# A change to a kernel

A Trainium2 kernel in raw Bass. Each change is traced through the code before it is run; then its result is given, and at the end why.

## The inputs

From the reference program:

~~~python
D_MODEL = 1024
BATCH = 1
SEQ = 256
DEPTH = 2
N_MIXERS = 2
N_POOL_GROUPS = 4
POOL_GROUP = D_MODEL // N_POOL_GROUPS
POOL_WINDOWS = (2, 4, 8, 16)
N_HEADS = 16
QK_NOPE = 64
QK_ROPE = 32
V_HEAD = 64
Q_LORA = D_MODEL // 4
KV_LORA = D_MODEL // 8
ROPE_THETA = 10000.0
D_FF = 11 * D_MODEL // 4
Q_BLOCK = 128
EPS = 1e-6
N_MOD = 9
N_POOL_LAYERS = (DEPTH + 1) // 2
N_MLA_LAYERS = DEPTH // 2
ATTN_SCALE = (QK_NOPE + QK_ROPE) ** -0.5
DEPTH_2 = 1
CONV_DIM = 512
CONV_WIDTH = 3
NSA_HEADS = 8
NSA_KV_GROUPS = 2
NSA_HPG = NSA_HEADS // NSA_KV_GROUPS
NSA_HEAD_DIM = 64
NSA_DIM = NSA_HEADS * NSA_HEAD_DIM
CMP_LEN = 32
CMP_STRIDE = 16
CMP_HIDDEN = 256
SLC_LEN = 64
SLC_TOPN = 8
SLC_FORCE_BONUS = 1e6
WINDOW = 512
NSA_QBLOCK = 64
GDN_HEADS = 4
GDN_HEAD_DIM = 128
GDN_DIM = GDN_HEADS * GDN_HEAD_DIM
GDN_CONV = 4
GDN_CHUNK = 64
N_BRANCH = 3
BRANCH_DIM = 512
D_IN = 3 * CONV_DIM + NSA_DIM + 6 * NSA_KV_GROUPS * NSA_HEAD_DIM + 3 * NSA_HEADS + 4 * GDN_DIM + 2 * GDN_HEADS
def setup_inputs(seed=0):
    out = dict(first_inputs(seed))
    for name, value in second_inputs(seed + 1).items():
        if name != "x":
            out[name + "_2"] = value
    return out
def setup_inputs(seed=0):
    import zlib
    import numpy as np
    out = dict(_drawn_inputs(seed))
    spreads = {}
    factors = {'pool_b': 3.349,
     'mla_q_norm': 4.126,
     'norm_mix_2': 5.455,
     'nsa_qk_gain_2': 57.127,
     'cmp_pe_2': 64.0,
     'gdn_a_log_2': 3.159,
     'gdn_out_gain_2': 64.0,
     'b_gate_2': 24.499,
     'norm_ffn_2': 19.041,
     'b_router_group_2': 26.766,
     'b_router_expert_2': 57.524,
     'cmp_w1_2': 3.42,
     'cmp_w2_2': 3.11}
    for name, (base, spread) in spreads.items():
        noise = np.random.default_rng([zlib.crc32(name.encode()), seed]).standard_normal(out[name].shape)
        drawn = base * np.exp(spread * noise) if base else spread * noise
        out[name] = __import__('jax').numpy.asarray(drawn.astype(out[name].dtype))
    for name, factor in factors.items():
        out[name] = (out[name] * factor).astype(out[name].dtype)
    return out
~~~

## The kernel

This version passes the check below. Parts that the changes do not touch are left out, as marked.

~~~python
from contextlib import ExitStack
import concourse.bass as bass
from concourse import mybir
F32 = mybir.dt.float32
F32R = mybir.dt.float32r
ALU = mybir.AluOpType
ACT = mybir.ActivationFunctionType
AX = mybir.AxisListType
P = 128
S = 256
D = 1024
KT = D // P
TT = S // P
# ... lines 14 to 19 left out
NF = 2816 // P
# ... lines 21 to 26 left out
E = 32
FE = 4
NP = E // 2
CAP = 64
ADA = [6, 18, 18, 6]
# ... lines 32 to 34 left out
BASE = {}
# ... lines 36 to 53 left out
def build(nc, stream, cols_d, ident_d, x_d, masks_d, out_d):
    ctx = ExitStack()
    with ctx:
        def sb(name, shape):
            return ctx.enter_context(nc.sbuf_tensor(name, shape, F32))
        names = {}
        def sem(name):
            if name not in names:
                names[name] = ctx.enter_context(nc.semaphore(name))
            return names[name]
# ... lines 64 to 66 left out
        H = sb("H", [P, KT, S])
        mem_at = nc.sbuf_base
        mem = sb("mem", [P, 26, 1024])
# ... lines 70 to 78 left out
        sg = sb("sg", [P, 2, S])
        eps = sb("eps", [P, 1])
        st = sb("st", [P, 512])
        psA = ctx.enter_context(nc.psum_tensor("psA", [P, 4, 512], F32))
        psG = ctx.enter_context(nc.psum_tensor("psG", [P, 2, 512], F32))
        psS = ctx.enter_context(nc.psum_tensor("psS", [P, 2, 512], F32))
        ident, ones, before = cst[:, 0:P], cst[:, P:2 * P], cst[:, 2 * P:3 * P]
        iota = cst[:, 3 * P:3 * P + CAP]
        fold = cst[:, 3 * P + CAP:3 * P + CAP + 32]
        band_w2 = cst[:, 3 * P + CAP + 32:4 * P + CAP + 32]
        def blk(i, n=1):
            return mem[:, i:i + n, :].rearrange("p a b -> p (a b)")
        def tiles(i, n=1, w=S):
            return blk(i, n).rearrange("p (t s) -> p t s", s=w)
# ... lines 93 to 97 left out
        Y, SQ = tiles(0, 2), tiles(2, 2)
        AHEAD = (1, 2, 3)
        LATE_AT = (4, 7, 10, 13, 23)
        ADW = blk(23, 2)[:, 0:12 * P].rearrange("p (m n) -> p m n", m=12)
        ADN = blk(25)[:, 0:6 * P].rearrange("p (m n) -> p m n", m=6)
        ADR = blk(23)
        ADRW, ADRN = blk(24)[:, 512:1024], blk(25)[:, 768:1024]
        parts = nc.alloc_sbuf_tensor_at("parts", [P, 26, 1024], F32R, offset=mem_at)
        def part(i, n=1):
            return parts[:, i:i + n, :].rearrange("p a b -> p (a b)")
        def tiles_r(a):
            return a.rearrange("p (t s) -> p t s", s=S)
        WG = [part(4 + 4 * b, 4).rearrange("p (h n) -> p h n", h=2) for b in range(2)]
        WD = [part(12 + 2 * b, 2).rearrange("p (h n) -> p h n", h=2) for b in range(3)]
        HP = part(18, 4).rearrange("p (h k s) -> p h k s", h=2, k=KT)
        U = blk(18, 2).rearrange("p (g t c) -> p g t c", g=4, t=TT)
        PBS, PSM = st[:, 472:480], st[:, 480:488]
        def band(g, t):
# ... lines 116 to 119 left out
            at = 2048 + sum((P + (1 << i)) + (P - 1 + (1 << i) if i else 0) for i in range(g)) + (P + half if t else 0)
            return chunk(BASE["pool"], at, at + b - a), a, b
        HY = part(0, 4).rearrange("p (h k s) -> p h k s", h=2, k=KT)
        WS = [part(i, 2).rearrange("p (h n) -> p h n", h=2) for i in (4, 6, 8)]
        AP = part(22).rearrange("p (b h s) -> p b h s", b=2, h=2)
        chunk_used, h_ready, x_ready = sem("chunk_used"), sem("h_ready"), sem("x_ready")
        full = [sem(f"chunk_full{j}") for j in range(RING)]
        def arrived(eng, n, i=0):
            if isinstance(i, int):
# ... lines 129 to 153 left out
        def _(sp):
# ... lines 155 to 168 left out
            with sp.Fori(2, BASE["moe"] // RING) as r:
                i = r * RING
                for j in range(RING):
                    sp.wait_ge(chunk_used, i + (j + 1 - RING))
                    sp.dma_start(ring[:, j, :], stream[bass.ds(i + j, 1), :, :].rearrange("o p n -> (o p) n")).then_inc(full[j], 16)
# ... lines 174 to 177 left out
            def late(r, p, i):
                n = NCHUNK + LATE * p + i
                src = stream[n, :, :] if isinstance(r, int) else \
                    stream[bass.ds(r * (6 * LATE) + n, 1), :, :].rearrange("o p n -> (o p) n")
                sp.dma_start(blk(LATE_AT[i], 3), src).then_inc(sem(f"late_{i}"), 16)
            def in_ring(r, n):
                src = stream[n, :, :] if isinstance(r, int) else \
                    stream[bass.ds(r * (6 * n_ring) + n, 1), :, :].rearrange("o p n -> (o p) n")
# ... lines 186 to 210 left out
        CQN, QH, KH = tiles(5), tiles(6, 4), tiles(10, 4)
        VH = blk(14, 2).rearrange("p (t c) -> p t c", t=TT)
        PB, PTB = tiles(16, 2, 512), tiles(18, 2, 512)
        MO = tiles(20, 2)
        LSQ, KR, RT = tiles(22)[:, 0:3], tiles(4)[:, 0], tiles(4)[:, 1]
        HB = H[:, 4:8, :]
        hparts = nc.alloc_sbuf_tensor_at("hparts", [P, 2, 1024], F32R, offset=h_at)
        UQ, UKV, UZ = tiles(11), tiles(17), tiles(22)
        UK = H[:, 0:4, :]
        CV = [tiles(11), tiles(10), tiles(12)]
        CT, CX, CC, CY = act[:, 0], act[:, 1], sg[:, 0], sg[:, 1]
# ... lines 222 to 224 left out
        HID = sg[:, 1, 0:120].rearrange("p (y m g c) -> p y m g c", y=2, m=2, g=2)
        VG = blk(13)[:, 0:512].rearrange("p (y t c) -> p y t c", y=2, t=TT)
        VGC = blk(13)[0:NCMP, 512:768].rearrange("p (g c) -> p g c", g=2)
        KGC = blk(13)[:, 768:768 + 2 * NCMP].rearrange("p (g c) -> p g c", g=2)
        NPB = [blk(b) for b in (12, 14)]
        NPTB = [blk(b) for b in (21, 22)]
        GT = st[:, 0:64].rearrange("p (t c) -> p t c", t=TT)
        GATE = st[:, 64:64 + 48].rearrange("p (t c) -> p t c", t=TT)
# ... lines 233 to 245 left out
        def per_unit(t, n):
            return t[:, n * GH:(n + 1) * GH][:, :, None].to_broadcast([P, GH, P])
        def units(b):
            return blk(b).rearrange("p (u s) -> p u s", u=NU)
# ... lines 250 to 255 left out
        GSQ = tiles(20, 2)
        KX, VB = units(20), H[:, 0:4, :].rearrange("p t s -> p (t s)").rearrange("p (u s) -> p u s", u=NU)
        WT, UU = blk(13)[:, 0:512].rearrange("p (h s) -> p h s", h=GH), units(15)
        SST = blk(16)[:, 0:512].rearrange("p (h s) -> p h s", h=GH)
        VNEW = blk(16)[:, 512:1024].rearrange("p (h s) -> p h s", h=GH)
        OT = blk(12).rearrange("p (h n s) -> p h n s", h=GH, n=2)
        OSQ, YG = H[:, 0:4, :], tiles(21)
        NQSQ, NKSQ = tiles(21), HB[:, 0:2, :]
        MK = blk(24, 2)
        BM = [(tiles_r(part(23)), tiles_r(part(19))), (tiles_r(part(25)), tiles_r(hparts[:, 1, :])),
              (tiles_r(part(15)), tiles_r(part(16)))]
        def gate_tile(r, m, n=1):
            b = ((10, 20), (23, 19), (10, 20))[r][m // 4]
            return blk(b)[:, (m % 4) * S:(m % 4 + n) * S]
        def merged(m, n=1):
            if m < 4:
                return blk(18)[:, m * S:(m + n) * S]
            return H[:, m - 4:m - 4 + n, :].rearrange("p t s -> p (t s)")
        GDN_TILE = {0: 4, 1: 5, 2: 6, 3: 7, 6: 0, 7: 1, 8: 2, 9: 3, 12: 8, 13: 9, 14: 10, 15: 11}
        def kind(s):
            if s < 40:
                return "in", 0, 0
            for a, n, what, r in ((40, 8, "gate", 0), (48, 4, "branch", 0), (52, 8, "gate", 2),
                                  (60, 4, "branch", 2), (64, 8, "gate", 1), (72, 4, "branch", 1)):
# ... lines 280 to 292 left out
        def slot_out(s):
            b, a, n = slot_bank(s)
            return psG[:, b, a:a + n]
        EVAC, _n = {}, {"u_dve": 0, "u_act": 0}
        for _s in range(NFILL):
            _k = kind(_s)[0]
            _e = "u_dve" if _k == "branch" or (_k == "in" and (_s in GDN_TILE or 20 <= _s < 32)) else "u_act"
            if _e == "u_dve" or _k == "gate" or _s % 2 == 1:
# ... lines 301 to 308 left out
        GD = {n: i + 1 for i, n in enumerate(
            ["z", "g", "gc", "diff", "decl", "nr", "kq", "er", "kx", "vb", "lt", "att", "sst", "vn", "orr",
             "yg"])}
        SP_ = {n: i + 1 for i, n in enumerate(["cmp1", "fold", "w2", "sums", "vturn", "qrow", "krow"])}
        SA = {n: i + 1 for i, n in enumerate(["hpart", "qsq", "hid", "ksq", "kcsq", "root"])}
        SD = {n: i + 1 for i, n in enumerate(["bl", "kvc", "rr", "vg", "uq", "ready"])}
# ... lines 315 to 329 stand in the diff
        def _(pe):
            def mm(out, lhsT, rhs, start, stop):
                return nc.tensor.matmul(out, lhsT, rhs, start=start, stop=stop, skip_group_check=True)
            pe.wait_ge(sem("cst_in"), 16)
            def ada(g0, wide, g):
                pe.wait_ge(sem("ada_step"), g * 16 + (16 * (g0 - 1) + (8 if wide else 16)))
# ... lines 336 to 340 left out
            def ada_columns(g0, wide, g):
# ... lines 342 to 344 left out
                out = psS[:, 1, bass.ds(g * 18 + m0, n)].rearrange("p (i c) -> p c i", c=per)
                for m in range(per):
                    last = mm(out[:, m, :], (ADRW if wide else ADRN)[0:96, m * P:(m + 1) * P], ident[0:96, 0:96:32],
                              start=True, stop=True)
                last.then_inc(sem("ada_col"), 1)
            def idle(n, w=S):
                for _ in range(n):
                    mm(psG[:, 1, 0:w], ones, cst[:, 0:w], start=True, stop=True)
            def row(at, k, rhs, start, stop):
                return mm(at, silc[:, k:k + 1].to_broadcast([P, 32]), rhs, start=start, stop=stop)
            def first_ada(j):
# ... lines 356 to 364 left out
                else:
                    for q, k in enumerate(range(6) if j == 4 else (6, 7)):
                        for i in range(2):
                            a, at = (2 * q + i) * S, 32 * (2 * (k % 2) + i)
                            last = row(psA[at:at + 32, 1, 0:S], k, chunk(j, a, a + S), k < 2, k >= KT - 2)
# ... lines 370 to 377 left out
            def turn_ada(wide):
                pe.wait_ge(sem("ada_row"), 1 if wide else 2)
                for m in range(4 if wide else 2):
                    if wide:
                        last = nc.tensor.transpose(psG[:, 0, m * 96:(m + 1) * 96], ADR[0:96, m * P:(m + 1) * P],
                                                   ident[0:96, 0:96])
                    else:
                        last = nc.tensor.transpose(psA[:, 3, m * P:(m + 1) * P], ADR[:, 512 + m * P:512 + (m + 1) * P],
                                                   ident)
# ... lines 387 to 398 left out
            def spread(n, post):
                if n or post:
                    idle(4 if n == 1 and post else 3, P)
                pe.wait_ge(sem("norm_inv"), norm_at(n, post) + 1)
                for g in range(4):
                    last = mm(norm_rows(post)[:, 64 * g:64 * g + 64], ident[:, 32 * g:32 * g + 1].to_broadcast([P, P]),
                              RC, start=(g == 0), stop=True)
                last.then_inc(sem("norm_row"), 1)
            def pre_sums(n):
                for k in range(KT):
                    if k % 2 == 0:
                        if n and k < 6:
                            idle(1 if k else 9, P)
# ... lines 412 to 414 left out
            def pre_norm(n):
                pre_sums(n)
                spread(n, False)
                idle(2 if n in (6, 7) else 4, P)
# ... lines 419 to 427 left out
            def ffn(t0, nf, layer, na=0, g0=0):
                def gate_up(i, f):
# ... lines 430 to 433 left out
                    for u in range(2):
                        out = psG[:, t % 2, u * S:(u + 1) * S]
# ... lines 436 to 453 left out
                def first_gate_up():
                    w = WG[0]
                    def term(u, g, h, k):
                        return mm(psG[:, t0 % 2, u * S:(u + 1) * S], w[:, g, u * SLOT + k * P:u * SLOT + (k + 1) * P],
# ... lines 458 to 539 left out
            def pool():
                c = BASE["pool"]
                arrived(pe, c)
                def mapped(g):
                    for k in range(2):
                        pe.wait_ge(h_ready, 8 + 2 * g + k + 1)
                        a = (2 * g + k) * S
                        for u in range(TT):
                            last = mm(psG[:, g % 2, u * S:(u + 1) * S], H[:, 2 * g + k, u * P:(u + 1) * P],
                                      chunk(c, a, a + S), start=(k == 0 and u == 0), stop=(k == 1))
                    last.then_inc(sem("pool_map"), 1)
                def mixed(g):
                    pe.wait_ge(sem("pool_u_ac" if g % 2 else "pool_u_ve"), g // 2 + 1)
                    for d in range(2):
                        for u in range(TT):
# ... lines 555 to 692 left out
            def hybrid():
# ... lines 694 to 834 left out
                def transpose_inverse(y):
                    for i in range(4):
                        last = nc.tensor.transpose(psA[:, y, i * P:(i + 1) * P], TM[:, 4 * y + i, :], ident)
# ... lines 838 to 946 left out
                for y in range(2):
                    for t in range(TT):
                        last = nc.tensor.transpose(psA[:, 3, (y * TT + t) * P:(y * TT + t + 1) * P],
                                                   UKV[:, 2 * y + 1, t * P:(t + 1) * P], ident)
                s_step("vturn", last)
                fill(44)
                def halves(b, a, t):
                    for e in range(2):
                        last = mm(b[64 * e:64 * e + 64, a:a + S], ident[0:12, 2 * t + e:2 * t + e + 1].to_broadcast([12, 64]),
                                  sg[0:12, 0, :], start=True, stop=True)
# ... lines 957 to 980 left out
                def turn(p):
# ... lines 982 to 985 left out
                    for g in range(2):
                        a = 384 * g
                        if y == 0:
                            for i in range(TT):
                                last = nc.tensor.transpose(psS[0:NCMP, g, i * P:(i + 1) * P],
                                                           NPB[p % 2][:, a + i * NCMP:a + (i + 1) * NCMP], ident)
                        else:
                            for j, o in enumerate((S, 0, P)):
                                last = nc.tensor.transpose(psS[:, g, j * P:(j + 1) * P],
                                                           NPB[p % 2][:, a + o:a + o + P], ident)
                    last.then_inc(sem("nsa_tr"), 1)
                def product(p):
# ... lines 998 to 1004 left out
                    if y == 0:
                        for g in range(2):
                            last = mm(psG[64 * g:64 * g + 64, 1, 0:S], VGC[:, g, 64 * g:64 * g + 64],
                                      src[0:NCMP, 384 * g:384 * g + S], start=True, stop=False)
                    else:
                        for kt, (o, w) in enumerate(((0, S), (P, P))):
                            for g in range(2):
                                a = 384 * g + S * kt
                                last = mm(psG[64 * g:64 * g + 64, 1, o:S], VG[:, y - 1, kt, 64 * g:64 * g + 64],
# ... lines 1014 to 1038 left out
                        last = mm(psA[:, m // 2, (m % 2) * S:(m % 2 + 1) * S],
                                  chunk(cc, s * SLOT + k * P, s * SLOT + k * P + P), merged(k),
                                  start=(m % 2 == 0 and k == 0), stop=(k == KT - 1))
                    if s == 2:
                        last.then_inc(chunk_used, 1)
                last.then_inc(sem("hyb_acc"), 1)
# ... lines 1045 to 1052 stand in the diff
                    last = mm(psS[r:r + 36, 0, 0:S], chunk(c, a, a + 36), H[:, k, :], start=(k < 2), stop=(k >= KT - 2))
                    if k % 2 == 1 and k < KT - 1:
                        token(0, k - 1)
# ... lines 1056 to 1062 stand in the diff
                pe.wait_ge(sem("rt_lgy"), 1)
                for t in range(TT):
                    out = psS[:, 0, S + t * 36:S + (t + 1) * 36]
                    last = mm(out, LGX[0:100, t * P:(t + 1) * P], FO[0:100, :], start=True, stop=True)
                last.then_inc(sem("rt_lgt"), 1)
# ... lines 1068 to 1080 stand in the diff
                gather_half(0, 0, 1)
            def gather_half(r, p, b):
# ... lines 1083 to 1091 stand in the diff
                return chunk(c + g // 6, a, a + n)
            def pair_half(r, p, g, a=0, n=512):
                if g < 48 - 6 * LATE:
                    return half(BASE["moe"] + (8 - LATE) * p, g, a, n)
                a += (g % 6) * 512
                return blk(LATE_AT[(g - 48 + 6 * LATE) // 6], 3)[:, a:a + n]
            def half_arrived(r, p, g):
                if g < 48 - 6 * LATE:
                    arrived(pe, BASE["moe"] + (8 - LATE) * p + g // 6, r * (6 * (8 - LATE)))
                else:
                    pe.wait_ge(sem(f"late_{g // 6 - 8 + LATE}"), r * (6 * 16) + 16 * (p + 1))
            def half_used(ins):
                ins.then_inc(chunk_used, 1)
# ... lines 1105 to 1115 stand in the diff
                    for u in range(2):
                        if u == 1:
                            pe.wait_ge(sem("sp_stout"), r * 6 + (p + 1))
                        for k in range(KT):
                            for e in range(2):
                                g = (u * KT + k) * 2 + e
                                if g % 6 == 0:
                                    half_arrived(r, p, g)
                                last = mm(psS[64 * e:64 * e + 64, u, :], XE[:, k, e * CAP:(e + 1) * CAP],
# ... lines 1125 to 1128 left out
                def turn(r, p):
                    pe.wait_ge(sem("sp_act"), r * 6 + (p + 1))
                    for f in range(FE):
                        last = nc.tensor.transpose(psS[:, 0, f * P:(f + 1) * P], HACT[:, f * P:(f + 1) * P], ident)
                    last.then_inc(sem("sp_ht"), 1)
                def down(r, p):
                    pe.wait_ge(sem("sp_htout"), r * 6 + (p + 1))
                    for h in range(2):
                        if p < NP - 1 or not isinstance(r, int):
                            pe.wait_ge(sem("sp_xe"), r * 12 + (2 * (p + 1) + h + 1))
                        for f in range(FE):
                            for e in range(2):
                                g = 2 * 2 * KT + (h * FE + f) * 2 + e
                                if g % 6 == 0:
                                    half_arrived(r, p, g)
                                last = mm(psG[64 * e:64 * e + 64, h, :], HT[:, f, e * CAP:(e + 1) * CAP],
                                          pair_half(r, p, g), start=(f == 0), stop=(f == FE - 1))
# ... lines 1146 to 1149 left out
                def scatter(r, p, final=False):
                    pe.wait_ge(sem("sp_ys"), r * 12 + 2 * (p + 1))
                    first = isinstance(r, int) and p == 0
                    for m in range(KT):
                        for h in (1, 0):
                            last = mm(psA[:, m // 2, (m % 2) * S:(m % 2 + 1) * S], YS[:, h, m * P:(m + 1) * P],
                                      SELT[:, p % 2, :], start=(first and m % 2 == 0 and h == 1),
# ... lines 1157 to 1159 left out
                def step(r, p):
                    gate_up(r, p)
                    if p or not isinstance(r, int):
                        scatter(r, p - 1)
                    turn(r, p)
                    if not isinstance(r, int) or p < NP - 1:
# ... lines 1166 to 1179 left out
            def dense():
                t0 = 4 * NF
                pe.wait_ge(sem("rt_gate"), 1)
                for t in range(TT):
                    last = nc.tensor.transpose(psS[0:E, 1, t * P:(t + 1) * P], ROUTE[:, t * E:(t + 1) * E], ident)
                last.then_inc(sem("dn_tr"), 1)
                pe.wait_ge(sem("dn_gt"), 1)
                for j in range(NP):
                    if j >= 2:
                        pe.wait_ge(sem("dn_bc"), j - 1)
                    for i in range(2):
                        e = 2 * j + i
                        last = mm(psG[:, j % 2, i * S:(i + 1) * S], ident[0:E, e:e + 1].to_broadcast([E, P]),
                                  rstd[0:E, :], start=(i == 0), stop=True)
                    last.then_inc(sem("dn_ps"), 1)
                pe.wait_ge(sem("dn_bc"), NP)
                def step(r, p):
# ... lines 1197 to 1199 left out
                    for j in range(8):
                        e, f = divmod(j, FE)
                        pe.wait_ge(sem("act_ready"), r * 48 + (n + j - 1))
                        for u in range(2):
                            for k in range(KT):
                                last = mm(psG[:, j % 2, u * S:(u + 1) * S],
                                          pair_half(r, p, (u * KT + k) * 2 + e, f * P, P), H[:, k, :],
# ... lines 1207 to 1210 left out
                    for h in range(2):
                        for f in range(FE):
                            for e in range(2):
                                g = 2 * 2 * KT + (h * FE + f) * 2 + e
                                if g % 6 == 0:
                                    half_arrived(r, p, g)
                                for m in range(4 * h, 4 * h + 4):
                                    first = isinstance(r, int) and p == 0 and e == f == 0 and m % 2 == 0
                                    last = mm(psA[:, m // 2, (m % 2) * S:(m % 2 + 1) * S],
                                              pair_half(r, p, g, (m % 4) * P, P), HD[:, e * FE + f, :],
                                              start=first, stop=(e == 1 and f == FE - 1))
# ... lines 1222 to 1234 left out
            idle(10)
            for j in range(4):
                first_ada(j)
                if j < 2:
                    idle(3)
                if j == 2:
                    pre_sums(0)
                    idle(2)
# ... lines 1243 to 1246 left out
            idle(1)
# ... lines 1248 to 1271 left out
            with pe.If(n <= CAP):
# ... lines 1273 to 1277 left out
        def _(ac):
            A = nc.scalar.activation
            ch = Chain(ac, "act_step")
            def root(dst, ps, scale):
                A(dst, ps, ACT.Sqrt, bias=eps[:, 0:1], scale=scale).then_inc(sem("root_ready"), 1)
# ... lines 1283 to 1288 left out
            def norm_root(post):
                A(RC, psS[:, 0 if post else 1, 0:64], ACT.Sqrt, bias=eps[:, 0:1], scale=1.0 / D)\
# ... lines 1291 to 1309 left out
            def pre_norm(n, layer=None):
# ... lines 1311 to 1320 left out
                if n == 1:
                    for k in range(KT):
                        ac.wait_ge(sem("h_scaled"), k + 1)
                        A(H[:, k, :], H[:, k, :], ACT.Identity, bias=pre_cols(1)[1](k)).then_inc(h_ready, 1)
                if layer is not None:
# ... lines 1326 to 1328 left out
                    for k in range(KT):
# ... lines 1330 to 1332 left out
                        A(HP[:, 0, k, :], H[:, k, :], ACT.Identity, bias=shift(k)).then_inc(sem("h_hi"), 1)
# ... lines 1334 to 1344 left out
            def post_norm(n, done, i, s, layer=None):
# ... lines 1346 to 1370 left out
                if n != 1:
                    for k in range(2, 6):
                        last = A(Y[:, k, :], psA[:, k // 2, (k % 2) * S:(k % 2 + 1) * S], ACT.Copy,
                                 scale=modC[:, i, s, k:k + 1])
# ... lines 1375 to 1378 left out
            def silu(i, t):
# ... lines 1380 to 1382 left out
                A(sg[:, t % 2, :], psG[:, t % 2, 0:S], ACT.Silu).then_inc(sem("silu_ready"), 1)
# ... lines 1384 to 1419 left out
            def mla():
# ... lines 1421 to 1429 left out
                A(KH[64:P, 0:HEADS:2, :], KR[64:P, None, :].to_broadcast([64, HEADS // 2, S]), ACT.Copy)
# ... lines 1431 to 1434 left out
                A(KH[0:64, 1:HEADS:2, :], KR[0:64, None, :].to_broadcast([64, HEADS // 2, S]), ACT.Copy)
# ... lines 1436 to 1444 left out
                def soft(h):
# ... lines 1446 to 1448 left out
                    for t in range(TT):
# ... lines 1450 to 1458 left out
                for u in range(HEADS):
# ... lines 1460 to 1464 left out
                    A(PTB[:, u % 4, :], psG[:, u % 2, :], ACT.Copy).then_inc(sem("mla_pt"), 1)
# ... lines 1466 to 1469 left out
            def hybrid():
# ... lines 1471 to 1476 left out
                def pair(s):
                    return psG[:, s // 2 % 2, :].rearrange("p (a s) -> p a s", a=2)
                def gate(s):
# ... lines 1480 to 1482 left out
                def tick(s):
                    what, r, m = kind(s)
                    ac.wait_ge(sem("slot_done"), s + 1)
                    if what == "gate" and s >= 48:
                        gate(s)
# ... lines 1488 to 1499 left out
                    elif what == "gate" and s < 48 and s % 2 == 1:
                        gate(s - 1)
                        gate(s)
# ... lines 1503 to 1510 left out
                for k in range(KT):
                    ac.wait_ge(h_ready, 8 * 6 + k + 1)
                    A(HY[:, 0, k, :], H[:, k, :], ACT.Copy).then_inc(sem("hy_hi"), 1)
# ... lines 1514 to 1524 left out
                ch.link(A(EGC, EGC, ACT.Exp, scale=-1.0))
# ... lines 1526 to 1534 left out
                A(DEC, DEC, ACT.Exp, scale=-1.0)
# ... lines 1536 to 1558 left out
                for lev in range(1, 7):
                    for y in range(2):
                        ac.wait_ge(sem("gdn_p1"), 2 * lev - 1 + y)
                        A(blk(16)[:, 512 * y:512 * y + 512], psA[:, y, :], ACT.Copy).then_inc(sem("gdn_p1out"), 1)
# ... lines 1563 to 1597 left out
                g_step("oroot", A(rstd[0:4, :], psA[0:4, 0, 0:S], ACT.Sqrt, bias=eps[0:4, 0:1], scale=1.0 / P))
                tick(42)
                after("nsa_pe", SP_, "sums")
                A(sg[0:12, 0, :], psS[0:12, 0, 0:S], ACT.Sqrt, bias=eps[0:12, 0:1], scale=1.0 / 64)
                s_step("root", A(RKC, psS[:, 1, 0:2 * NCMP], ACT.Sqrt, bias=eps[:, 0:1], scale=1.0 / 64))
# ... lines 1603 to 1608 left out
                def soft(p):
                    t, y = PAIRS[p]
                    ac.wait_ge(sem("nsa_max"), p + 1)
                    for g in range(2):
                        for i in range(TT):
# ... lines 1614 to 1626 left out
                def outcome(t):
                    ac.wait_ge(sem("nsa_pv"), 3 * t + 3)
                    A(BM[1][0][:, t, :], psG[:, 1, 0:S], ACT.Copy).then_inc(sem("branch_hi"), 1)
# ... lines 1630 to 1641 left out
                copy(11)
                tick(70)
                outcome(3)
                tick(71)
                sigmoids(1, 71)
                tick(72)
# ... lines 1648 to 1656 stand in the diff
                def selected(r, p):
                    ac.wait_ge(sem("sp_st"), r * 2 + (p + 1))
                    A(SELT[:, p % 2, :], psS[:, 1, 0:S], ACT.Copy)
                    for e in range(2):
                        q = slice(64 * e, 64 * e + 64)
                        last = A(GSL[q, p % 2:p % 2 + 1], psS[q, 1, S + e:S + e + 1], ACT.Copy)
                    last.then_inc(sem("sp_stout"), 1)
                def outcome(r, p, h):
# ... lines 1665 to 1670 left out
                    A(YS[:, 0, h * 512:(h + 1) * 512], psG[:, h, :], ACT.Copy, scale=GSL[:, p % 2:p % 2 + 1])\
                        .then_inc(sem("sp_yh"), 1)
                def step(r, p):
                    ac.wait_ge(sem("sp_gu"), r * 2 + (p + 1))
                    A(HSIL, psS[:, 0, :], ACT.Silu).then_inc(sem("sp_si"), 1)
                    ac.wait_ge(sem("sp_ht"), r * 2 + (p + 1))
                    A(HT.rearrange("p f s -> p (f s)"), psS[:, 0, :], ACT.Copy).then_inc(sem("sp_htout"), 1)
                    if not isinstance(r, int) or p < NP - 1:
# ... lines 1679 to 1689 left out
            def dense():
                for j in range(NP):
                    ac.wait_ge(sem("dn_ps"), j + 1)
                    A(GB[j // 8][:, j % 8 * 512:(j % 8 + 1) * 512], psG[:, j % 2, :], ACT.Copy).then_inc(sem("dn_bc"), 1)
                with ac.Fori(0, E * FE, 2) as i:
# ... lines 1695 to 1725 left out
            with ac.If(n <= CAP):
# ... lines 1727 to 1731 left out
        def _(ve):
# ... lines 1733 to 1819 left out
            def pre_norm(n, layer=None):
# ... lines 1821 to 1826 left out
                scale, shift = pre_cols(n)
                if layer is not None or shift is None or n == 1:
                    for k in range(KT):
                        V.scalar_tensor_tensor(H[:, k, :], X[:, k, :], scale(k), rows, ALU.mult, ALU.mult)\
                            .then_inc(sem("h_scaled") if n == 1 else h_ready, 1)
                else:
                    for b in range(2):
                        link(V.tensor_tensor(H[:, 4 * b:4 * b + 4, :], X[:, 4 * b:4 * b + 4, :],
                                             rows[:, None, :].to_broadcast([P, 4, S]), ALU.mult))
                        for k in range(4 * b, 4 * b + 4):
                            V.tensor_scalar(H[:, k, :], H[:, k, :], scale(k), shift(k),
# ... lines 1838 to 1840 left out
                if layer is not None:
                    for k in range(KT):
                        ve.wait_ge(sem("h_hi"), 8 * layer + k + 1)
                        V.scalar_tensor_tensor(HP[:, 1, k, :], H[:, k, :], shift(k), HP[:, 0, k, :],
# ... lines 1845 to 1850 left out
            def post_norm(n, done, layer, s):
# ... lines 1852 to 1872 left out
                def scaled(b):
                    if n != 1 and b in (1, 2):
                        ve.wait_ge(sem("y_mod"), 2 * m + b)
                    V.tensor_tensor(Y[:, 2 * b:2 * b + 2, :], Y[:, 2 * b:2 * b + 2, :],
                                    norm_rows(True)[:, None, :].to_broadcast([P, 2, S]), ALU.mult)\
# ... lines 1878 to 1886 left out
            def ffn(c0, t0, nf, na=0, g0=0, ahead=None, sums=None):
                def hidden(i, f):
                    ve.wait_ge(sem("silu_ready"), i + (t0 + f + 1))
                    V.tensor_tensor(act[:, f % 2, :], sg[:, f % 2, :], psG[:, f % 2, S:2 * S],
# ... lines 1891 to 1924 left out
                    if f == whole and sums:
                        ve.wait_ge(sem("ada_col"), sums[3])
                        if sums[3] == 6:
                            ve.wait_ge(sem("ada_rest"), 1)
                            mod_out(0, 16, 2)
                        mod_out(*sums[0:3])
# ... lines 1931 to 1943 stand in the diff
                    .then_inc(sem("sp_xe"), 1)
            def sparse():
                def hidden(r, p):
                    ve.wait_ge(sem("sp_si"), r * 2 + (p + 1))
                    V.tensor_tensor(HACT, HSIL, psS[:, 1, :], ALU.mult).then_inc(sem("sp_act"), 1)
                def low(r, p):
                    for h in range(2):
                        ve.wait_ge(sem("sp_yh"), r * 4 + (2 * p + h + 1))
                        V.scalar_tensor_tensor(YS[:, 1, h * 512:(h + 1) * 512], psG[:, h, :], GSL[:, p % 2:p % 2 + 1],
                                               YS[:, 0, h * 512:(h + 1) * 512], ALU.mult, ALU.subtract)\
                            .then_inc(sem("sp_ys"), 1)
                def step(r, p):
                    hidden(r, p)
                    if not isinstance(r, int) or p < NP - 1:
                        xe(r, p + 1, 0)
                        xe(r, p + 1, 1)
                    if not isinstance(r, int) or p < NP - 2:
# ... lines 1961 to 1969 left out
            def dense():
                ve.wait_ge(sem("dn_tr"), 1)
                V.tensor_copy(rstd[0:E, :], psS[0:E, 1, 0:S]).then_inc(sem("dn_gt"), 1)
                ve.wait_ge(sem("dn_bc"), NP)
                for q in range(2):
                    with ve.Fori(0, NP // 2) as p:
                        for j in range(8):
                            t = 4 * NF + j
                            ve.wait_ge(sem("silu_ready"), p * 8 + (4 * NP * q + t + 1))
                            V.tensor_tensor(sg[:, t % 2, :], sg[:, t % 2, :],
                                            GB[q][:, bass.ds(p * (2 * S) + (j // FE) * S, S)], ALU.mult)\
                                .then_inc(sem("gated"), 1)
                            ve.wait_ge(sem("gated"), p * 8 + (4 * NP * q + j + 1))
                            V.tensor_tensor(HD[:, j, :], sg[:, t % 2, :], psG[:, t % 2, S:2 * S],
# ... lines 1984 to 1990 left out
            def pool():
                link(V.tensor_tensor(PSM, col("pool_scale", 0, 8), modC[:, 0, 1, :], ALU.mult))
                def taken(g):
                    ve.wait_ge(sem("pool_map"), g + 1)
                    V.tensor_copy(U[:, g].rearrange("p t c -> p (t c)"), psG[:, g % 2, :])\
# ... lines 1996 to 2004 left out
            def mla():
# ... lines 2006 to 2014 left out
                V.tensor_tensor(RT, psG[:, 0, 0:S], sin, ALU.mult)
# ... lines 2016 to 2025 left out
                def query(j):
                    ve.wait_ge(sem("mla_qps"), j + 1)
                    src = psG[:, j, :] if j < 2 else psS[:, 0, :]
# ... lines 2029 to 2033 left out
                def scaled(h):
                    ve.wait_ge(sem("mla_exp"), 2 * h + 2)
                    link(V.reciprocal(FAC[:, h % 2, :], SUM[:, h % 2, :]))
                    for t in range(TT):
# ... lines 2038 to 2050 left out
            def hybrid():
# ... lines 2052 to 2099 left out
                def merge(s):
# ... lines 2101 to 2104 left out
                    else:
                        t = (act, sg)[s % 2][:, :, :].rearrange("p a s -> p (a s)")
# ... lines 2107 to 2139 left out
                for k in range(KT):
                    ve.wait_ge(sem("hy_hi"), k + 1)
                    V.tensor_tensor(HY[:, 1, k, :], H[:, k, :], HY[:, 0, k, :], ALU.subtract)\
# ... lines 2143 to 2146 left out
                dt3 = col("dt", 0, 4)[:, None, :].to_broadcast([P, 2, 4])
# ... lines 2148 to 2154 left out
                link(V.tensor_tensor(g3, g3, AL[:, None, :].to_broadcast([P, 2, 4]), ALU.mult))
                g_step("g", V.tensor_scalar(GG, GG, -1.0, None, ALU.mult))
                tick(1)
                for t in range(TT):
# ... lines 2159 to 2301 left out
                def scaled(p):
# ... lines 2303 to 2306 left out
                    gate = GATE[:, :, y * 8 + t:y * 8 + t + 5:4].rearrange("p i g -> p g i")
# ... lines 2308 to 2496 left out
def _pack_stream(a):
    import numpy as np
    out = np.zeros((NCHUNK + NP * LATE, P, CHUNK), np.float32)
    def put(name, parts, at=0):
# ... lines 2501 to 2521 left out
    for j in range(4):
        w_in, w_out = a["ffn_w_in"][j // 2, j % 2], a["ffn_w_out"][j // 2, j % 2]
        up = w_in.reshape(KT, P, 2, NF, P)
        at = [BASE[f"ffn{j}"] + ffn_pos(f, ADA[j + 1] if j < 3 else 0) for f in range(NF)]
# ... lines 2526 to 2573 left out
    gate = a["w_gate_2"][0].reshape(KT, P, 3, KT, P)
# ... lines 2575 to 2585 left out
    gate, up = (a[n][0].reshape(E, KT, P, FE * P) for n in ("w_expert_gate_2", "w_expert_up_2"))
# ... lines 2587 to 2669 left out
~~~

## The check

Each version is built for the chip and then run in the instruction-level simulator with its race detector on. The run must end, and the outputs must be finite and agree with the reference within bounds. A version can fail by a data race, a semaphore race, a deadlock, NaN or inf, wrong values, a read of memory that it has not written, or a refusal by the build. The simulator fills memory that was never written with NaN and refuses most reads of bytes that still belong to an earlier tile. The race detector takes semaphore waits and drains, with what follows from them, as order. Queue order serves between TensorE's matmuls and transposes, except in the row-tile case below; on another engine it does not order a compute instruction's write after an earlier compute instruction's read, whatever the distance. It also counts as data races, when nothing orders them, two engines on one PSUM bank and 32-partition quadrant, reads included; two matmuls from different row tiles of one tiling mode into one bank and quadrant; and two Pool instructions in which different Q7 cores both read or both write the same 16 partitions, the cores being counted from each operand's start partition. A wait on an engine's compute instruction covers its earlier compute instructions. Most reads of SBUF or PSUM bytes last written under another tensor's name are refused, padding included.

## Change 1, to the kernel above

~~~diff
--- before.py
+++ after.py
@@ -315,15 +315,17 @@
         PAIRS = [(t, y) for t in range(NSA_T) for y in range(3)]
         ASG = blk(22)[:, 0:64].rearrange("p (t e) -> p t e", t=TT)
         POS = blk(22)[:, 64:128].rearrange("p (t e) -> p t e", t=TT)
-        SEL = blk(0)[:, 0:512].rearrange("p (b t s) -> p b t s", b=2, t=TT)
-        GSL = blk(0)[:, 512:514]
-        SELT = part(1)[:, 0:512].rearrange("p (b s) -> p b s", b=2)
+        SEL = [[blk(22)[:, a:a + P] for a in at] for at in ((384, 640), (768, 896))]
+        SELR = part(0)[:, 0:512].rearrange("p (b t s) -> p b t s", b=2, t=TT)
+        SELT = part(0)[:, 512:1024].rearrange("p (b s) -> p b s", b=2)
+        GSL = blk(22)[:, 256:258]
         YS = part(2, 2).rearrange("p (h n) -> p h n", h=2)
-        HTOK, XE = tiles(16, 2, D), tiles(18, 1, P)
+        HTOK, XE = [[part(16), part(17)], [part(1), part(19)]], tiles(18, 1, P)
+        LESS = part(22)[:, 512:512 + P]
         ROUTE = blk(20)
         LGX, EX, FO = ROUTE[:, 704:704 + S], ROUTE[:, 256:266], ROUTE[:, 192:228]
-        HT = blk(19)[:, 0:512].rearrange("p (f s) -> p f s", f=FE)
-        HACT, HSIL = blk(21)[:, 0:512], blk(21)[:, 512:1024]
+        HT = blk(21)[:, 512:1024].rearrange("p (f s) -> p f s", f=FE)
+        HACT, HSIL = blk(21)[:, 0:512], sg.rearrange("p b s -> p (b s)")
         GB = blk(0, 4), blk(16, 4)
         HD = tiles(21, 2)
         @block.tensor
@@ -1045,8 +1047,8 @@
             def router():
                 c = BASE["out"] + 2
                 def token(t, k):
-                    return nc.tensor.transpose(psA[:, 2 * t + k // 4, (k % 4) * P:(k % 4 + 1) * P],
-                                               H[:, k, t * P:(t + 1) * P], ident)
+                    return mm(psA[:, 2 * t + k // 4, (k % 4) * P:(k % 4 + 1) * P], H[:, k, t * P:(t + 1) * P], ident,
+                              start=(k % 4 == 0), stop=False)
                 for k in range(KT):
                     pe.wait_ge(h_ready, 8 * 7 + k + 1)
                     a, r = 2 * SLOT + k * 36, 64 * (k % 2)
@@ -1056,7 +1058,8 @@
                         token(0, k)
                 last.then_inc(chunk_used, 1)
                 for k in (KT - 2, KT - 1):
-                    token(0, k)
+                    last = token(0, k)
+                last.then_inc(sem("rt_htok"), 1)
                 for k in range(3):
                     token(1, k)
                 pe.wait_ge(sem("rt_lgx"), 1)
@@ -1068,13 +1071,20 @@
                 for k in range(3, KT):
                     last = token(1, k)
                 last.then_inc(sem("rt_htok"), 1)
-                idle(22, P)
+                idle(8, P)
+                for t in range(TT):
+                    pe.wait_ge(sem("htok_high"), t + 1)
+                    for b in range(2):
+                        last = mm(psA[:, 2 * t + b, :], LESS, HTOK[0][t][:, b * 512:(b + 1) * 512],
+                                  start=False, stop=True)
+                    last.then_inc(sem("htok_rest"), 1)
+                    idle(4, P)
                 pe.wait_ge(sem("rt_asg"), 1)
                 mm(psS[:, 1, 0:E], before, ASG[:, 0, :], start=True, stop=True)
                 mm(psS[:, 1, E:2 * E], before, ASG[:, 1, :], start=False, stop=False)
                 mm(psS[:, 1, E:2 * E], ones, ASG[:, 0, :], start=False, stop=True).then_inc(sem("rt_cnt"), 1)
                 idle(4, P)
-                pe.wait_ge(sem("htok_out"), 1)
+                pe.wait_ge(sem("htok_out"), TT)
                 gather_half(0, 0, 0)
                 pe.wait_ge(sem("rt_max1"), 1)
                 nc.tensor.transpose(psS[0:1, 0, 0:P], blk(22)[:, 128:129], ident).then_inc(sem("rt_max1t"), 1)
@@ -1083,9 +1093,11 @@
                 if b == 0:
                     pe.wait_ge(sem("sp_sel"), r * 6 + (p + 1))
                 for k in range(4 * b, 4 * b + 4):
-                    for t in range(TT):
-                        last = mm(psG[:, b, (k % 4) * P:(k % 4 + 1) * P], HTOK[:, t, k * P:(k + 1) * P],
-                                  SEL[:, p % 2, t, :], start=(k % 4 == 0 and t == 0), stop=(t == 1))
+                    for h in (1, 0):
+                        for t in range(TT):
+                            last = mm(psG[:, b, (k % 4) * P:(k % 4 + 1) * P], HTOK[h][t][:, k * P:(k + 1) * P],
+                                      SELR[:, p % 2, t, :], start=(k % 4 == 0 and h == 1 and t == 0),
+                                      stop=(h == 0 and t == 1))
                 last.then_inc(sem("sp_ga"), 1)
             def half(c, g, a=0, n=512):
                 a += (g % 6) * 512
@@ -1105,11 +1117,11 @@
             def sparse():
                 def select(r, p):
                     for t in range(TT):
-                        nc.tensor.transpose(psS[:, 1, t * P:(t + 1) * P], SEL[:, p % 2, t, :], ident)
+                        nc.tensor.transpose(psS[:, 1, t * P:(t + 1) * P], SEL[p % 2][t], ident)
                     for t in range(TT):
                         a = t * E + 2 * p
                         gate = ROUTE[:, a:a + 2] if isinstance(r, int) else ROUTE[:, bass.ds(r * 12 + a, 2)]
-                        last = mm(psS[:, 1, S:S + 2], SEL[:, p % 2, t, :], gate, start=(t == 0), stop=(t == 1))
+                        last = mm(psS[:, 1, S:S + 2], SEL[p % 2][t], gate, start=(t == 0), stop=(t == 1))
                     last.then_inc(sem("sp_st"), 1)
                 def gate_up(r, p):
                     pe.wait_ge(sem("sp_xe"), r * 12 + 2 * (p + 1))
@@ -1648,9 +1660,16 @@
             def router():
                 ac.wait_ge(chunk_used, BASE["out"] + 3)
                 A(LGX[64:100], psS[64:100, 0, 0:S], ACT.Copy).then_inc(sem("rt_lgy"), 1)
+                A(LESS, ident, ACT.Copy, scale=-1.0)
                 A(ROUTE[0:1, 1000:1001], eps[0:1, 0:1], ACT.Exp)
-                ac.wait_ge(sem("rt_htok"), 1)
-                A(HTOK.rearrange("p t (b n) -> p (t b) n", b=2), psA[:, :, :], ACT.Copy).then_inc(sem("htok_out"), 1)
+                for t in range(TT):
+                    ac.wait_ge(sem("rt_htok"), t + 1)
+                    A(HTOK[0][t].rearrange("p (b n) -> p b n", b=2), psA[:, 2 * t:2 * t + 2, :], ACT.Copy)\
+                        .then_inc(sem("htok_high"), 1)
+                for t in range(TT):
+                    ac.wait_ge(sem("htok_rest"), t + 1)
+                    A(HTOK[1][t].rearrange("p (b n) -> p b n", b=2), psA[:, 2 * t:2 * t + 2, :], ACT.Copy)\
+                        .then_inc(sem("htok_out"), 1)
                 ac.wait_ge(sem("rt_max"), 1)
                 A(EX, EX, ACT.Exp).then_inc(sem("rt_exp"), 1)
             def sparse():
@@ -1931,13 +1950,16 @@
             def selection(r, p):
                 if p >= 2 or not isinstance(r, int):
                     ve.wait_ge(sem("sp_st"), r * 2 + (p - 1))
-                for t in range(TT):
-                    a = t * E + 2 * p
-                    pos = blk(22)[:, 64 + a:66 + a] if isinstance(r, int) else blk(22)[:, bass.ds(r * 4 + (64 + a), 2)]
-                    last = V.tensor_tensor(SEL[:, p % 2, t, :].rearrange("p (e s) -> p e s", e=2),
-                                           iota[:, None, :].to_broadcast([P, 2, CAP]),
-                                           pos[:, :, None].to_broadcast([P, 2, CAP]), ALU.is_equal)
-                last.then_inc(sem("sp_sel"), 1)
+                for out in (SELR[:, p % 2], SEL[p % 2]):
+                    for t in range(TT):
+                        a = t * E + 2 * p
+                        pos = blk(22)[:, 64 + a:66 + a] if isinstance(r, int) else blk(22)[:, bass.ds(r * 4 + (64 + a), 2)]
+                        to = out[t] if isinstance(out, list) else out[:, t, :]
+                        last = V.tensor_tensor(to.rearrange("p (e s) -> p e s", e=2),
+                                               iota[:, None, :].to_broadcast([P, 2, CAP]),
+                                               pos[:, :, None].to_broadcast([P, 2, CAP]), ALU.is_equal)
+                    if not isinstance(out, list):
+                        last.then_inc(sem("sp_sel"), 1)
             def xe(r, p, b):
                 ve.wait_ge(sem("sp_ga"), r * 4 + (2 * p + b + 1))
                 V.tensor_copy(XE[:, 4 * b:4 * b + 4, :].rearrange("p k s -> p (k s)"), psG[:, b, :])\
~~~

### Trace

1. Hunks in order.
 - Names: `SEL` becomes four F32 pieces of block 22 at 384, 640, 768 and 896. New are `SELR` at part(0) 0:512 and `LESS` at part(22) 512:640. `SELT` moves to part(0) 512:1024, `GSL` to block 22 256:258, `HT` to block 21 512:1024, and `HSIL` to `sg`. `HTOK` becomes F32R: high in parts 16 and 17, low in parts 1 and 19.
 - PE router: `token` is a matmul, `rt_htok` rises twice, residual matmuls wait `htok_high` and raise `htok_rest`, and `htok_out` is waited to 2.
 - Gather: four matmuls per k, on `HTOK[h][t]` and `SELR`.
 - `select` reads `SEL[p % 2][t]`.
 - ACT router: writes `LESS`, two high copies and two low copies.
 - VE `selection`: writes `SELR`, raises `sp_sel`, then writes `SEL`.

2. Layout of block 22: `ASG` 0:64, `POS` 64:128, column 128, `GSL` 256:258, SEL[0] 384:512 and 640:768, `LESS` 512:640, SEL[1] 768:896 and 896:1024. No two overlap. The VE router's own temporaries are in left-out lines and cannot be judged. Block 21 holds `HACT` 0:512 and `HT` 512:1024. Block 0 is filled exactly, to 1024. Block 18 keeps `XE`, and part(19), freed by `HT`, takes low t=1. Part(1), freed by `SELT`, takes low t=0. The late weights use 4 to 15 and 23 to 25, so none meets these. No SBUF is added.

3. Does the token matmul compute the transpose? `H[:, k, t*P..]` is lhsT and `ident` is rhs, so out = H.T. Flags: k=0 starts bank 2t, k=1,2,3 write other columns with clear bits and overwrite, and k=4 starts bank 2t+1. For t=0 the order is 0..5 in the loop, then 6, 7; for t=1 it is 0,1,2, then 3..7. A bank's starter always comes first. Idle matmuls write `psG` only, so they clear no psA bits.

4. Residual: `LESS` is -ident, so psA[p, n] gains -high[p, n] with `start=False`. The Trainium skill's PSUM page says a matmul without first_mm adds where the bit is set, and the tokens set the bit on all 512 columns. ACT reads do not change bits. Result: value minus high, which ACT rounds again into low. Width is 512 fp32, one bank. Both operands are F32R, written by ACT under `parts`, so rounding and name agree.

5. Reading psA before any `stop=True`: can the copy see a partial group? The token values are complete, `rt_htok` sits on the last token, and that PSUM page permits a synchronised read mid-group. `mm` also passes `skip_group_check=True`.

6. Semaphore order. PE: `rt_htok` 1, t=1 tokens, `rt_htok` 2, wait `htok_high` 1, matmuls on banks 0 and 1, `htok_rest` 1, wait `htok_high` 2, banks 2 and 3, `htok_rest` 2. ACT: wait `rt_htok` 1, high0; wait 2, high1; wait `htok_rest` 1, low0; wait 2, low1. PE's t=0 residual needs only high0, so no cycle arises. `rt_lgy` is raised before ACT waits `rt_htok`, so PE reaches token(1,3).

7. Bank conflicts: high0 reads banks 0 and 1 while PE writes t=1 tokens into 2 and 3. High1 reads 2 and 3 while the t=0 residual writes 0 and 1. Low0 reads 0 and 1 while PE writes 2 and 3, and that write waited for high1. Low1 follows `htok_rest` 2. A later scatter into psA comes after `pe.wait_ge(sem("htok_out"), TT)`.

8. `LESS` is written by ACT before high0; `htok_high` 1 covers it. Its bytes were hybrid scratch. ACT has waited `chunk_used`, raised by PE after `h_ready` from VE's norm 7, so the hybrid readers are behind it. The same chain protects parts 1 and 19.

9. Gather: for bank b, k=4b starts with h=1, t=0 and clears the bank; 15 further matmuls follow. Each column group sums low0, low1, high0, high1 against the one-hot `SELR`. An exact 0/1 survives F32R, so the value is high plus rounded residual, close to fp32. `SELR` is covered by `sp_sel`, raised after its t=1 write.

10. `SEL` is now written after `sp_sel`, and `select` has no wait of its own. Is the read ordered for p=0? VE runs `selection(0, 0)` as one function. PE waits `sp_sel` 1 before it transposes column 128 and raises `rt_max1t`. VE cannot wait for `rt_max1t` ahead of `selection(0, 0)` without deadlocking the passing code. So VE's evaluation of that row follows the `SEL` writes in program order. The branch `pe.If(n <= CAP)` depends on that value, and a wait on a later VE instruction covers the earlier ones. The exact loading lines are left out, but the dependence on n closes this.

11. Middle trip: VE's step p is `hidden(p)`, `xe(p+1)`, and then, under `p < NP - 2`, the left-out next selection, p+2. So `SEL` for p+1 precedes `hidden(p)`. PE's `turn(p)` waits `sp_act` p+1, raised by `hidden(p)`, before the left-out tail, where `select(p+1)` must lie because `gate_up(p+1)` needs `sp_stout`. Ordered.

12. Overwrites: `selection(p)` waits `sp_st` for p-2, so `select(p-2)` has read `SEL`. `xe(p-1)` had also waited `sp_ga`, so `SELR` of p-2 has been gathered. `sp_sel` still rises once per pair, since only the non-list branch increments.

13. `HSIL` in `sg`: ACT writes it after `sp_gu` p+1, and VE reads it after `sp_si`. The next write waits `sp_gu` p+2, after PE's `turn(p)` saw `sp_act`. `HT` is written after `sp_ht`, which PE raises behind the previous `down`. `sg` holds 512 floats, equal to psS[:, 0, :].

14. Dense path: ACT writes `GB` over blocks 0 to 3 and 16 to 19. It waits `dn_ps`, raised by PE after `dn_gt` from VE, so VE's `SELR` and `XE` writes and PE's gathers are behind. `HD` overlays `SEL` and `LESS`, whose last router readers and writers precede it.

15. Legality: `Copy` with scale -1.0, `is_equal` into F32R, and F32 transposes of `SEL` with F32 `ident` are all ordinary. No Pool or DMA operand touches PSUM.

16. No fault follows from the printed lines. The riskiest access is PE's read of the late-written `SEL`, closed by `sp_act` in `turn` and by n for p=0. What remains is hidden use of block 22 columns by the router. The forecast is a pass.

Verdict before the run: it passes the check (chance of passing: 80 in 100).

### Result

The version passed the check.

## Why change 1 passed

A near version read memory that it had not written, or went out of bounds:

~~~text
RuntimeError: Attempt to read data for sbuf tensor mem (id: 9) accessed memory that's potentially conflicting with
  - parts_49 (line 105, 
~~~

From that version to this one:

~~~diff
--- before.py
+++ after.py
@@ -316,5 +316,5 @@
         ASG = blk(22)[:, 0:64].rearrange("p (t e) -> p t e", t=TT)
         POS = blk(22)[:, 64:128].rearrange("p (t e) -> p t e", t=TT)
-        SEL = blk(0)[:, 0:512].rearrange("p (b t s) -> p b t s", b=2, t=TT)
+        SEL = [[blk(22)[:, a:a + P] for a in at] for at in ((384, 640), (768, 896))]
         SELR = part(0)[:, 0:512].rearrange("p (b t s) -> p b t s", b=2, t=TT)
         SELT = part(0)[:, 512:1024].rearrange("p (b s) -> p b s", b=2)
@@ -1118,9 +1118,9 @@
                 def select(r, p):
                     for t in range(TT):
-                        nc.tensor.transpose(psS[:, 1, t * P:(t + 1) * P], SEL[:, p % 2, t, :], ident)
+                        nc.tensor.transpose(psS[:, 1, t * P:(t + 1) * P], SEL[p % 2][t], ident)
                     for t in range(TT):
                         a = t * E + 2 * p
                         gate = ROUTE[:, a:a + 2] if isinstance(r, int) else ROUTE[:, bass.ds(r * 12 + a, 2)]
-                        last = mm(psS[:, 1, S:S + 2], SEL[:, p % 2, t, :], gate, start=(t == 0), stop=(t == 1))
+                        last = mm(psS[:, 1, S:S + 2], SEL[p % 2][t], gate, start=(t == 0), stop=(t == 1))
                     last.then_inc(sem("sp_st"), 1)
                 def gate_up(r, p):
@@ -1951,11 +1951,14 @@
                 if p >= 2 or not isinstance(r, int):
                     ve.wait_ge(sem("sp_st"), r * 2 + (p - 1))
-                for t in range(TT):
-                    a = t * E + 2 * p
-                    pos = blk(22)[:, 64 + a:66 + a] if isinstance(r, int) else blk(22)[:, bass.ds(r * 4 + (64 + a), 2)]
-                    last = V.tensor_tensor(SELR[:, p % 2, t, :].rearrange("p (e s) -> p e s", e=2),
-                                           iota[:, None, :].to_broadcast([P, 2, CAP]),
-                                           pos[:, :, None].to_broadcast([P, 2, CAP]), ALU.is_equal)
-                last.then_inc(sem("sp_sel"), 1)
+                for out in (SELR[:, p % 2], SEL[p % 2]):
+                    for t in range(TT):
+                        a = t * E + 2 * p
+                        pos = blk(22)[:, 64 + a:66 + a] if isinstance(r, int) else blk(22)[:, bass.ds(r * 4 + (64 + a), 2)]
+                        to = out[t] if isinstance(out, list) else out[:, t, :]
+                        last = V.tensor_tensor(to.rearrange("p (e s) -> p e s", e=2),
+                                               iota[:, None, :].to_broadcast([P, 2, CAP]),
+                                               pos[:, :, None].to_broadcast([P, 2, CAP]), ALU.is_equal)
+                    if not isinstance(out, list):
+                        last.then_inc(sem("sp_sel"), 1)
             def xe(r, p, b):
                 ve.wait_ge(sem("sp_ga"), r * 4 + (2 * p + b + 1))
~~~

The easiest place to break is the two-name use of the one-hot selection. The gather multiplies F32R `HTOK[h][t]` by `SELR`, a view of `parts`. `select` transposes the selection with F32 `ident` and reads it through `SEL`, a view of `mem`. The deciding rule is the check's: most reads of bytes last written under another tensor's name are refused.

In the near version `SEL` was `blk(0)[:, 0:512]`, the same bytes as `part(0)[:, 0:512]`, and `selection` wrote only `SELR`. The message says a read of `mem` met bytes conflicting with `parts_49`. It does not print the reading instruction; likely it is in `select`.

Here `for out in (SELR[:, p % 2], SEL[p % 2])` makes VectorE write both copies, each under the name its reader uses. `SEL` lies in block 22 at 384:512, 640:768, 768:896 and 896:1024. `LESS`, a `parts` view, takes 512:640, between the first two pieces, so no `SEL` byte is last written under `parts`.

The second write comes after the `sp_sel` increment. For middle pairs the later wait on `sp_act` in `turn` covers it, since `hidden` follows it on VectorE. What the near version would do on a chip was not run; the refusal concerns names.

The trace in hindsight. The forecast was right. Steps 2, 9, 10 and 11 carry most of it: the layout without overlap, the gather on `SELR`, and the order of the late `SEL` write. The trace checked names for `LESS` and `HTOK` in step 4, but never stated that `SEL` needs its own write under `mem`; that is the line the near version lacked. Step 10 rested on left-out lines for how n is loaded, step 11 on the left-out place of `select`, and step 13 on the left-out order of `down` and `turn`. The pass settles these doubts, and the router's hidden use of block 22 from step 2, only for the simulator's check and only for the side of `If(n <= CAP)` that the run took, which the result does not name.

To carry over. When a buffer gains a second view under another tensor's name and dtype, check for every reader that the last write of those bytes went through the reader's name; where one value feeds readers of both names, look for two writes to separate bytes and for the order of the one that follows the increment.
